# A change to a kernel

A Trainium2 kernel in Tile. Each change is traced through the code before it is run; then its result is given, and at the end why.

## The inputs

From the reference program:

~~~python
D_MODEL = 2048
BATCH = 1
SEQ = 256
DEPTH = 2
DEC_BATCH = 1
DEC_SEQ = 32
PAST_LEN = 256
CHUNK = 64
Q_BLOCK = 128
N_MIXERS = 2
N_RG = (DEPTH + 1) // 2
N_ATTN = DEPTH // 2
D_RNN = D_MODEL
RG_BLOCKS = 16
RG_BLK = D_RNN // RG_BLOCKS
RG_CONV_W = 4
RG_C = 8.0
N_HEADS = 8
HEAD_DIM = D_MODEL // (2 * N_HEADS)
D_ATT = 2 * N_HEADS * HEAD_DIM
D_FF = 5632
FFN_CONV_W = 3
EPS = 1e-6
NEG_INF = -1e30
kernel_name = "hybrid_rglru_diffattn_convffn_stream_step"
_drawn_inputs = setup_inputs
def setup_inputs(seed: int = 0) -> dict:
    key = jax.random.key(seed)
    ks = jax.random.split(key, 32)
    f32 = jnp.float32
    nrm = lambda k, shape, s: jax.random.normal(k, shape, f32) * s
    u_lam = jax.random.uniform(ks[13], (N_RG, D_RNN), f32, minval=0.9, maxval=0.999)
    return {
        "x_prompt": nrm(ks[0], (BATCH, SEQ, D_MODEL), 1.0),
        "x_sample": nrm(ks[1], (DEC_BATCH, DEC_SEQ, D_MODEL), 1.0),
        "state_rglru_conv": nrm(ks[2], (N_RG, DEC_BATCH, RG_CONV_W - 1, D_RNN), 1.0),
        "state_rglru_h": nrm(ks[3], (N_RG, DEC_BATCH, D_RNN), 0.5),
        "cache_attn_k": nrm(ks[4], (N_ATTN, DEC_BATCH, PAST_LEN, 2 * N_HEADS, HEAD_DIM), 1.0),
        "cache_attn_v": nrm(ks[5], (N_ATTN, DEC_BATCH, PAST_LEN, N_HEADS, 2 * HEAD_DIM), 1.0),
        "state_ffn_conv": nrm(ks[6], (DEPTH, DEC_BATCH, FFN_CONV_W - 1, 2 * D_FF), 1.0),
        "rg_norm": 1.0 + nrm(ks[7], (N_RG, D_MODEL), 0.02),
        "rg_w_in": nrm(ks[8], (N_RG, D_MODEL, 2 * D_RNN), D_MODEL ** -0.5),
        "rg_conv_w": nrm(ks[9], (N_RG, RG_CONV_W, D_RNN), RG_CONV_W ** -0.5),
        "rg_conv_b": nrm(ks[10], (N_RG, D_RNN), 0.01),
        "rg_gate_w": nrm(ks[11], (N_RG, RG_BLOCKS, RG_BLK, 2 * RG_BLK), RG_BLK ** -0.5),
        "rg_gate_b": nrm(ks[12], (N_RG, RG_BLOCKS, 2 * RG_BLK), 0.01),
        "rg_log_lambda": jnp.log(u_lam) - jnp.log1p(-u_lam),
        "rg_w_out": nrm(ks[14], (N_RG, D_RNN, D_MODEL), D_RNN ** -0.5),
        "at_norm": 1.0 + nrm(ks[15], (N_ATTN, D_MODEL), 0.02),
        "at_w_qkv": nrm(ks[16], (N_ATTN, D_MODEL, 3 * D_ATT), D_MODEL ** -0.5),
        "at_lambda": nrm(ks[17], (N_ATTN, 4, HEAD_DIM), 0.1),
        "at_subln": 1.0 + nrm(ks[18], (N_ATTN, 2 * HEAD_DIM), 0.02),
        "at_w_out": nrm(ks[19], (N_ATTN, D_ATT, D_MODEL), D_ATT ** -0.5),
        "ffn_norm": 1.0 + nrm(ks[20], (DEPTH, D_MODEL), 0.02),
        "ffn_w_up": nrm(ks[21], (DEPTH, D_MODEL, 2 * D_FF), D_MODEL ** -0.5),
        "ffn_conv_w": nrm(ks[22], (DEPTH, FFN_CONV_W, 2 * D_FF), FFN_CONV_W ** -0.5),
        "ffn_conv_b": nrm(ks[23], (DEPTH, 2 * D_FF), 0.01),
        "ffn_w_down": nrm(ks[24], (DEPTH, D_FF, D_MODEL), D_FF ** -0.5),
        "final_norm": 1.0 + nrm(ks[25], (D_MODEL,), 0.02),
    }
def setup_inputs(seed=0):
    import zlib
    import numpy as np
    out = dict(_drawn_inputs(seed))
    spreads = {}
    factors = {'rg_gate_b': 8.0,
     'at_norm': 2.732,
     'at_subln': 5.736,
     'ffn_conv_b': 4.666,
     'final_norm': 2.722}
    for name, (base, spread) in spreads.items():
        noise = np.random.default_rng([zlib.crc32(name.encode()), seed]).standard_normal(out[name].shape)
        drawn = base * np.exp(spread * noise) if base else spread * noise
        out[name] = __import__('jax').numpy.asarray(drawn.astype(out[name].dtype))
    for name, factor in factors.items():
        out[name] = (out[name] * factor).astype(out[name].dtype)
    return out
~~~

## The kernel

This version passes the check below. Parts that the changes do not touch are left out, as marked.

~~~python
import math
from contextlib import ExitStack
import numpy as np
import concourse.bacc as bacc
import concourse.bass as bass
import concourse.tile as tile
from concourse import bass_utils, mybir
from concourse.masks import make_identity
F32 = mybir.dt.float32
F32R = mybir.dt.float32r
I32 = mybir.dt.int32
AF = mybir.ActivationFunctionType
OP = mybir.AluOpType
AX = mybir.AxisListType
P = 128
D = 2048
NS, NP = 32, 256
T = NS + NP
KC = D // P
DFF = 5632
NF = DFF // P
HALF = NF // 2
NH = 8
EPS = 1e-6
NEG = -1e30
LAM0 = 0.8 - 0.6 * math.exp(-0.3 * 1)
SCALE = 128.0 ** -0.5
REC_W = 296
REC_N = 292
REC_P = 36
UP_W = 292
UP_N = 290
UP_P = 34
RG_COLS = {}
FF_COLS = {}
# ... lines 36 to 41 left out
N_RG = _cols(RG_COLS, [("norm", KC), ("cw", 4 * KC), ("cb", KC), ("gb", 2 * KC), ("ll", KC),
                       ("h0", KC), ("hist", 3 * KC), ("an", KC), ("sub", 2), ("fin", KC)])
N_FF = _cols(FF_COLS, [("n0", KC), ("n1", KC)]
             + [(f"{k}{l}", n * 2 * NF) for l in range(2) for k, n in (("w", 3), ("b", 1), ("h", 2))])
class Stream:
# ... lines 47 to 49 left out
        self.done = set()
        self.seq = 0
    def at(self, due, fn):
        self.pending.append((due, self.seq, fn))
        self.seq += 1
    def chain(self, base, *stages):
        if stages:
            lag, fn = stages[0]
            def run():
                fn()
                self.chain(base, *stages[1:])
            self.at(base + lag, run)
    def run_due(self, now):
        while True:
            ready = [e for e in self.pending if e[0] <= now]
# ... lines 65 to 69 left out
    def force(self, keys):
        while any(k not in self.done for k in keys):
            e = min(self.pending, key=lambda a: (a[0], a[1]))
            self.pending.remove(e)
            e[2]()
def trunk(ctx, tc, d, prefetch=5, ahead=3):
    nc = tc.nc
    S = Stream()
    const = ctx.enter_context(tc.tile_pool(name="const", bufs=1))
    main = ctx.enter_context(tc.tile_pool(name="main", bufs=1))
    wpool = ctx.enter_context(tc.tile_pool(name="wpool", bufs=4))
    com = ctx.enter_context(tc.tile_pool(name="com", bufs=2))
    pacc = ctx.enter_context(tc.tile_pool(name="pacc", bufs=4, space=bass.MemoryType.PSUM))
    psS = ctx.enter_context(tc.tile_pool(name="psS", bufs=1, space=bass.MemoryType.PSUM))
    psA = ctx.enter_context(tc.tile_pool(name="psA", bufs=2, space=bass.MemoryType.PSUM))
    x = [main.tile([P, T], F32, tag=f"x{c}", name=f"x{c}") for c in range(KC)]
    xh = [main.tile([P, T], F32R, tag=f"xh{c}", name=f"xh{c}") for c in range(KC)]
    xl = [main.tile([P, T], F32R, tag=f"xl{c}", name=f"xl{c}") for c in range(KC)]
    Hh = [main.tile([P, T], F32R, tag=f"Hh{c}", name=f"Hh{c}") for c in range(KC)]
    Hl = [main.tile([P, T], F32R, tag=f"Hl{c}", name=f"Hl{c}") for c in range(KC)]
    crg = const.tile([P, N_RG], F32, tag="crg", name="crg")
    cff = const.tile([P, N_FF], F32, tag="cff", name="cff")
    ones = const.tile([P, P], F32, tag="ones", name="ones")
    ident = const.tile([P, P], F32, tag="ident", name="ident")
    lam = const.tile([P, 4], F32, tag="lam", name="lam")
    spc = const.tile([P, 6, KC], F32, tag="spc", name="spc")
    subc = const.tile([P, 2], F32, tag="subc", name="subc")
    st_conv = const.tile([P, KC, 2, 3], F32, tag="st_conv", name="st_conv")
    st_h = const.tile([P, KC, 2], F32, tag="st_h", name="st_h")
    st_ff = const.tile([P, 2 * NF, 2, 2], F32, tag="st_ff", name="st_ff")
    recbuf = [const.tile([P, REC_W], F32, tag=f"rec{i}", name=f"rec{i}") for i in range(2)]
    upbuf = [const.tile([P, UP_W], F32, tag=f"up{i}", name=f"up{i}") for i in range(3)]
    def rg(name, i, n=1):
        o = RG_COLS[name][0] + i
        return crg[:, o:o + n]
    def ff(name, i, n=1):
        o = FF_COLS[name][0] + i
        return cff[:, o:o + n]
    def r32(t):
        return t.bitcast(F32)
    def split(hi, lo, src):
        nc.scalar.activation(hi, src, AF.Copy)
        nc.vector.tensor_sub(lo, src, r32(hi))
    def norm_hi(c, gcol):
        nc.scalar.activation(xh[c], x[c], AF.Copy, scale=gcol)
    def norm_lo(c, gcol, key):
        nc.vector.scalar_tensor_tensor(xl[c], x[c], gcol, r32(xh[c]), op0=OP.mult, op1=OP.subtract)
        S.done.add((key, c))
    acc_box = {}
    def norm_sq(c):
        sq = com.tile([P, T], F32, tag="sq", name="sq")
        nc.scalar.activation(sq, x[c], AF.Square)
        if c == 0:
            acc_box["a"] = com.tile([P, T], F32, tag="ssq", name="ssq", bufs=1)
            nc.gpsimd.tensor_copy(acc_box["a"], sq)
        else:
            nc.gpsimd.tensor_add(acc_box["a"], acc_box["a"], sq)
    def rsqrt_row(total, n, tag, bufs):
        v = com.tile([P, T], F32, tag="nv", name="nv", bufs=1)
        z = com.tile([P, T], F32, tag="nz", name="nz", bufs=1)
        y = com.tile([P, T], F32, tag=tag, name=tag, bufs=bufs)
        nc.vector.tensor_scalar(v, total, 1.0 / n, EPS, op0=OP.mult, op1=OP.add)
        nc.vector.tensor_scalar(y.bitcast(I32), v.bitcast(I32), -0.5, float(0x5F3759DF),
                                op0=OP.mult, op1=OP.add)
        for _ in range(3):
            nc.vector.tensor_mul(z, y, y)
            nc.vector.scalar_tensor_tensor(z, z, -0.5, v, op0=OP.mult, op1=OP.mult)
            nc.vector.scalar_tensor_tensor(y, z, 1.5, y, op0=OP.add, op1=OP.mult)
        return y
    rb_box = {}
    def norm_row(key):
        ps = psA.tile([P, 512], F32, tag="A", name="ssq_ps")
        nc.tensor.matmul(ps[:, :T], ones, acc_box["a"], start=True, stop=True)
        rb_box["r"] = rsqrt_row(ps[:, :T], D, "rb", 1)
        S.done.add((key, "r"))
    def evac_scaled(dst, ps, key):
        S.force([(key, "r")])
        nc.vector.tensor_mul(dst, ps, rb_box["r"][:, :ps.shape[-1]])
    def tile_units(src, m, k0, cuts, hi, lo, need, done):
        st = {"ps": None}
        out = []
        n = sum(cuts)
        a = 0
        for w in cuts:
            ks = list(range(a, a + w))
            out.append(dict(src=src[m, :, (k0 + a) * P:(k0 + a + w) * P], ks=ks, hi=hi, lo=lo, st=st,
                            first=a == 0, last=a + w == n, need=[need(k) for k in ks], done=done,
                            pre=None))
            a += w
        return out
    def phase(tiles, group):
        out = []
        head, rest = tiles[:group], tiles[group:]
        for i in range(max(len(t) for t in head)):
            for t in head:
                if i < len(t):
                    out.append(t[i])
        for t in rest:
            out += t
        S.units += out
        return out
    def residual_done(m, gcol, key, final):
        def done(i, ps):
            def s1():
                nc.vector.tensor_add(x[m], x[m], ps[:, :T])
                if final is None:
                    return
                if final:
                    norm_sq(m)
                    nc.scalar.activation(x[m], x[m], AF.Copy, scale=gcol)
                    S.done.add((key, m))
                    return
                norm_hi(m, gcol)
                norm_sq(m)
                S.at(i + 2, lambda: norm_lo(m, gcol, key))
            S.at(i + 1, s1)
            if final is not None and m == KC - 1:
                S.at(i + 3, lambda: norm_row(key))
        return done
    rgp_cm = tc.tile_pool(name="rgp", bufs=2)
    rgp = rgp_cm.__enter__()
    pools = {"rg": (rgp_cm, rgp)}
    lamb = rgp.tile([P, 4, P], F32, tag="lamb", name="lamb", bufs=1)
    rgs = {}
    gws = {}
    def gate_weights_load(g):
        raw = rgp.tile([P, 512], F32, tag="gwr", name="gwr", bufs=2)
        nc.sync.dma_start(raw, d["w_gate"][g])
        gws[g] = [raw]
    def gate_weights_split(g):
        hi = rgp.tile([P, 512], F32R, tag="gwh", name="gwh")
        lo = rgp.tile([P, 512], F32R, tag="gwl", name="gwl")
        split(hi, lo, gws[g][0])
        gws[g] = [hi, lo]
    def rec_done(n):
        def done(i, ps):
            buf = recbuf[n % 2]
            e = rgs[n] = {}
            g, k = n // 2, n % 2
            def s1():
                nc.gpsimd.tensor_copy(buf[:, 0:3], rg("hist", 3 * n, 3))
                S.force([("n0", "r")])
                rb = rb_box["r"]
                nc.vector.tensor_mul(buf[:, 3:35], ps[:, 0:NS], rb[:, 0:NS])
                nc.vector.tensor_mul(buf[:, 39:295], ps[:, NS:T], rb[:, NS:T])
                e["xc"] = rgp.tile([P, REC_N], F32, tag="xc", name="xc", bufs=3)
                nc.scalar.activation(e["xc"], buf[:, 0:REC_N], AF.Identity,
                                     scale=rg("cw", n), bias=rg("cb", n))
                nc.gpsimd.tensor_copy(st_conv[:, n, 0, :], buf[:, 292:295])
                nc.gpsimd.tensor_copy(st_conv[:, n, 1, :], buf[:, 32:35])
            def s2():
                for t in range(1, 4):
                    nc.vector.scalar_tensor_tensor(e["xc"], buf[:, t:t + REC_N], rg("cw", t * KC + n),
                                                   e["xc"], op0=OP.mult, op1=OP.add)
                e["h"] = rgp.tile([P, REC_N], F32R, tag="xch", name="xch")
                nc.scalar.activation(e["h"], e["xc"], AF.Copy)
                if k == 0:
                    gate_weights_split(g)
            def s3():
                e["l"] = rgp.tile([P, REC_N], F32R, tag="xcl", name="xcl")
                nc.vector.tensor_sub(e["l"], e["xc"], r32(e["h"]))
            def s4():
                gp = psS.tile([P, 2, 512], F32, tag="S", name="gate_ps")
                wh, wl = gws[g]
                for j in range(2):
                    c0 = (2 * k + j) * P
                    o = gp[:, j, :REC_N]
                    nc.tensor.matmul(o, wh[:, c0:c0 + P], e["h"], start=True, stop=False)
                    nc.tensor.matmul(o, wh[:, c0:c0 + P], e["l"], start=False, stop=False)
                    nc.tensor.matmul(o, wl[:, c0:c0 + P], e["h"], start=False, stop=True)
                r = rgp.tile([P, REC_N], F32, tag="r", name="r", bufs=2)
                e["i"] = rgp.tile([P, REC_N], F32, tag="ip", name="ip", bufs=4)
                nc.scalar.activation(r, gp[:, 0, :REC_N], AF.Sigmoid, bias=rg("gb", 2 * n))
                nc.scalar.activation(e["i"], gp[:, 1, :REC_N], AF.Sigmoid, bias=rg("gb", 2 * n + 1))
                e["t"] = rgp.tile([P, REC_N], F32, tag="t", name="t", bufs=4)
                nc.scalar.activation(e["t"], r, AF.Tanh, scale=spc[:, 0, n:n + 1])
                nc.gpsimd.tensor_mul(e["i"], e["i"], e["xc"])
            def s5():
                e["q"] = rgp.tile([P, REC_N], F32, tag="q", name="q", bufs=2)
                e["a"] = rgp.tile([P, REC_N], F32, tag="a", name="a", bufs=4)
                nc.vector.tensor_scalar(e["q"], e["t"], 1.0, None, op0=OP.add)
                nc.vector.reciprocal(e["q"], e["q"])
                nc.vector.tensor_scalar(e["a"], e["q"], 2.0, -1.0, op0=OP.mult, op1=OP.add)
                nc.gpsimd.tensor_mul(e["i"], e["i"], e["q"])
            stages = [(1, s1), (2, s2), (3, s3), (4, s4), (5, s5)]
            if k == 1:
                def s6():
                    for q in (n - 1, n):
                        u = rgs[q]
                        nc.scalar.activation(u["t"], u["t"], AF.Sqrt, scale=4.0)
                        nc.gpsimd.tensor_mul(u["i"], u["i"], u["t"])
                def s7(q):
                    def f():
                        u = rgs[q]
                        u["hs"] = rgp.tile([P, T], F32, tag="hs", name="hs", bufs=3)
                        nc.vector.tensor_tensor_scan(u["hs"][:, 0:NS], u["a"][:, 0:NS], u["i"][:, 0:NS],
                                                     rg("h0", q), op0=OP.mult, op1=OP.add)
                        nc.vector.tensor_tensor_scan(u["hs"][:, NS:T], u["a"][:, REC_P:REC_N],
                                                     u["i"][:, REC_P:REC_N], 0.0,
                                                     op0=OP.mult, op1=OP.add)
                        nc.gpsimd.tensor_copy(st_h[:, q, :], u["hs"][:, NS - 1:T:NP])
                        S.done.add(("hs", q))
                    return f
                stages += [(6, s6), (7, s7(n - 1)), (7, s7(n))]
            S.chain(i, *stages)
        return done
    def gate_done(n):
        def done(i, ps):
            e = {}
            k = n % 2
            def s1():
                e["y"] = rgp.tile([P, T], F32, tag="y", name="y", bufs=3)
                evac_scaled(e["y"], ps[:, :T], "n0")
            def s2():
                nc.scalar.activation(e["y"], e["y"], AF.Gelu_apprx_tanh)
            def s3():
                S.force([("hs", n)])
                nc.gpsimd.tensor_mul(e["y"], e["y"], rgs[n]["hs"])
            def s4():
                nc.scalar.activation(Hh[n], e["y"], AF.Copy)
            def s5():
                nc.vector.tensor_sub(Hl[n], e["y"], r32(Hh[n]))
                S.done.add(("H0", n))
            w = 0 if k else 2
            S.chain(i, (1, s1), (2 + w, s2), (3 + w, s3), (4 + w, s4), (4 + w, s5))
        return done
    ffx = {}
    def up_done(l, half, j, branch, pair):
        def done(i, ps):
            f = branch * NF + half * HALF + j
            key = f"n{2 * l + 1}"
            def s1():
                buf = pair.setdefault(("buf", branch), upbuf[ffx["n"] % 3])
                ffx["n"] += 1
                nc.gpsimd.tensor_copy(buf[:, 0:2], ff(f"h{l}", 2 * f, 2))
                S.force([(key, "r")])
                rb = rb_box["r"]
                nc.vector.tensor_mul(buf[:, 2:34], ps[:, 0:NS], rb[:, 0:NS])
                nc.vector.tensor_mul(buf[:, 36:292], ps[:, NS:T], rb[:, NS:T])
                c = pair[branch] = ffx["pool"].tile([P, UP_N], F32, tag=f"c{branch}", name="c")
                nc.scalar.activation(c, buf[:, 0:UP_N], AF.Identity,
                                     scale=ff(f"w{l}", f), bias=ff(f"b{l}", f))
                nc.gpsimd.tensor_copy(st_ff[:, f, 0, :], buf[:, 290:292])
                nc.gpsimd.tensor_copy(st_ff[:, f, 1, :], buf[:, 32:34])
            def s2():
                c, buf = pair[branch], pair[("buf", branch)]
                for t in range(1, 3):
                    nc.vector.scalar_tensor_tensor(c, buf[:, t:t + UP_N], ff(f"w{l}", t * 2 * NF + f), c,
                                                   op0=OP.mult, op1=OP.add)
            def s3():
                nc.scalar.activation(pair[0], pair[0], AF.Gelu_apprx_tanh)
            def s3b():
                h = pair["h"] = ffx["pool"].tile([P, T], F32, tag="h", name="h")
                g, u = pair[0], pair[1]
                nc.vector.tensor_mul(h[:, 0:NS], g[:, 0:NS], u[:, 0:NS])
                nc.vector.tensor_mul(h[:, NS:T], g[:, UP_P:UP_N], u[:, UP_P:UP_N])
                nc.scalar.activation(ffx["h"][j], h, AF.Copy)
            def s4():
                nc.vector.tensor_sub(ffx["l"][j], pair["h"], r32(ffx["h"][j]))
                S.done.add((("up", l, half), j))
            if branch == 0:
                S.chain(i, (1, s1), (2, s2), (3, s3))
            else:
                S.chain(i, (1, s1), (2, s2), (3, s3b), (4, s4))
        return done
    at = {}
    def head_cache_load(h):
        p = at["pool"]
        kr = p.tile([P, 2, NP], F32, tag="kr", name="kr", bufs=1)
        vr = p.tile([P, 2, NP], F32, tag="vr", name="vr", bufs=1)
        nc.sync.dma_start(kr, d["cache_k"][h])
        nc.sync.dma_start(vr, d["cache_v"][h])
        at[("cr", h)] = (kr, vr)
    def head_cache_split(h):
        p = at["pool"]
        kr, vr = at[("cr", h)]
        for nm, src in (("k", kr), ("v", vr)):
            hi = p.tile([P, 2, NP], F32R, tag=f"c{nm}h", name="ch", bufs=1)
            lo = p.tile([P, 2, NP], F32R, tag=f"c{nm}l", name="cl", bufs=1)
            split(hi, lo, src)
            at[("c" + nm, h)] = (hi, lo)
    def qk_done(h, which, j):
        def done(i, ps):
            e = {}
            def s1():
                if which == "q" and j == 0:
                    head_cache_load(h)
                p = at["pool"]
                e["f"] = p.tile([P, T], F32, tag="qkf", name="qkf", bufs=3)
                evac_scaled(e["f"], ps[:, :T], "n2")
                e["h"] = p.tile([P, T], F32R, tag=f"{which}h{j}", name="qkh", bufs=1)
                nc.scalar.activation(e["h"], e["f"], AF.Copy)
            def s2():
                p = at["pool"]
                e["l"] = p.tile([P, T], F32R, tag=f"{which}l{j}", name="qkl", bufs=1)
                nc.vector.tensor_sub(e["l"], e["f"], r32(e["h"]))
                at[(which, h, j)] = (e["h"], e["l"])
                if which == "k" and j == 0:
                    head_cache_split(h)
            S.chain(i, (1, s1), (2, s2))
            if which == "k":
                S.at(i + 3, lambda: nc.sync.dma_start(d["o_k"][2 * h + j], e["f"]))
                if j == 1:
                    S.chain(i, (4, lambda: scores(h)), (5, lambda: softmax(h)), (6, lambda: combine(h)),
                            (8, lambda: probs_t(h)), (9, lambda: probs_lo(h)))
        return done
    def mm3(o, a, b, start=True, stop=True):
        (ah, al), (bh, bl) = a, b
        nc.tensor.matmul(o, ah, bh, start=start, stop=False)
        nc.tensor.matmul(o, ah, bl, start=False, stop=False)
        nc.tensor.matmul(o, al, bh, start=False, stop=stop)
    def cut(pair, *sl):
        return tuple(t[sl] for t in pair)
    def scores(h):
        al = slice(None)
        sp = psS.tile([P, 2, 512], F32, tag="S", name="sc_ps")
        at[("sp", h)] = sp
        at[("ss", h)] = []
        for j in range(2):
            q, k = at[("q", h, j)], at[("k", h, j)]
            mm3(sp[:, j, 0:128], cut(q, al, slice(32, 160)), cut(k, al, slice(32, 160)))
            mm3(sp[:, j, 128:384], cut(q, al, slice(160, 288)), cut(k, al, slice(32, 288)))
            ss = psA.tile([P, 512], F32, tag="A", name="ss_ps")
            ck = cut(at[("ck", h)], al, j)
            mm3(ss[:, 0:256], cut(q, al, slice(0, 128)), ck)
            mm3(ss[:, 256:288], cut(q, al, slice(0, 128)), cut(k, al, slice(0, 32)))
            at[("ss", h)].append(ss)
        nc.vector.memset(sp[0:64, :, 64:128], NEG)
        nc.vector.memset(sp[0:64, :, 320:384], NEG)
    def softmax(h):
        p = at["pool"]
        sp, ss = at[("sp", h)], at[("ss", h)]
        mx = p.tile([P, 6], F32, tag="mx", name="mx")
        sm = p.tile([P, 6], F32, tag="sm", name="sm")
        mxs = p.tile([P, 2], F32, tag="mxs", name="mxs")
        sms = p.tile([P, 2], F32, tag="sms", name="sms")
        nc.vector.tensor_reduce(mx[:, 0:2], sp[:, :, 0:128], axis=AX.X, op=OP.max)
        nc.vector.tensor_reduce(mx[:, 2:4], sp[:, :, 128:384], axis=AX.X, op=OP.max)
        nc.vector.tensor_scalar(mx[:, 0:4], mx[:, 0:4], -SCALE, None, op0=OP.mult)
        for j in range(2):
            nc.vector.tensor_reduce(mxs[0:NS, j:j + 1], ss[j][0:NS, 0:T], axis=AX.X, op=OP.max)
        nc.vector.tensor_scalar(mxs[0:NS], mxs[0:NS], -SCALE, None, op0=OP.mult)
        pp = p.tile([P, 2, 384], F32, tag="pp", name="pp", bufs=1)
        pps = p.tile([P, 2, T], F32, tag="pps", name="pps", bufs=1)
        for b, (lo, hi) in enumerate(((0, 128), (128, 384))):
            for j in range(2):
                c = 2 * b + j
                nc.scalar.activation(pp[:, j, lo:hi], sp[:, j, lo:hi], AF.Exp, scale=SCALE,
                                     bias=mx[:, c:c + 1], accum_out=sm[:, c:c + 1])
        for j in range(2):
            nc.scalar.activation(pps[0:NS, j, :], ss[j][0:NS, 0:T], AF.Exp, scale=SCALE,
                                 bias=mxs[0:NS, j:j + 1], accum_out=sms[0:NS, j:j + 1])
        at[("p", h)] = (pp, pps, sm, sms)
    def combine(h):
        pp, pps, sm, sms = at[("p", h)]
        nc.vector.reciprocal(sm[:, 0:4], sm[:, 0:4])
        nc.vector.reciprocal(sms[0:NS], sms[0:NS])
        for c in (1, 3):
            nc.vector.tensor_scalar(sm[:, c:c + 1], sm[:, c:c + 1], lam[:, 3:4], None, op0=OP.mult)
        nc.vector.tensor_scalar(sms[0:NS, 1:2], sms[0:NS, 1:2], lam[0:NS, 3:4], None, op0=OP.mult)
        for b, (lo, hi) in enumerate(((0, 128), (128, 384))):
            nc.vector.tensor_scalar(pp[:, 0, lo:hi], pp[:, 0, lo:hi], sm[:, 2 * b:2 * b + 1], None,
                                    op0=OP.mult)
            nc.vector.scalar_tensor_tensor(pp[:, 0, lo:hi], pp[:, 1, lo:hi], sm[:, 2 * b + 1:2 * b + 2],
                                           pp[:, 0, lo:hi], op0=OP.mult, op1=OP.add)
        nc.vector.tensor_scalar(pps[0:NS, 0, :], pps[0:NS, 0, :], sms[0:NS, 0:1], None, op0=OP.mult)
        nc.vector.scalar_tensor_tensor(pps[0:NS, 0, :], pps[0:NS, 1, :], sms[0:NS, 1:2],
                                       pps[0:NS, 0, :], op0=OP.mult, op1=OP.add)
    def probs_t(h):
        p = at["pool"]
        pp, pps = at[("p", h)][:2]
        tp = psA.tile([P, 512], F32, tag="A", name="pt_ps")
        for b in range(2):
            nc.tensor.transpose(tp[:, 32 * b:32 * b + 32], pps[0:NS, 0, 128 * b:128 * b + 128],
                                ident[0:NS, 0:NS])
        for b in range(3):
            nc.tensor.transpose(tp[:, 64 + 128 * b:192 + 128 * b], pp[:, 0, 128 * b:128 * b + 128], ident)
        nc.tensor.transpose(tp[0:NS, 448:480], pps[0:NS, 0, 256:288], ident[0:NS, 0:NS])
        hi = p.tile([P, 480], F32R, tag="pth", name="pth", bufs=1)
        lo = p.tile([P, 480], F32R, tag="ptl", name="ptl", bufs=1)
        nc.scalar.activation(hi[:, 0:448], tp[:, 0:448], AF.Copy)
        nc.scalar.activation(hi[0:NS, 448:480], tp[0:NS, 448:480], AF.Copy)
        at[("pt", h)] = (hi, lo, tp)
    def probs_lo(h):
        hi, lo, tp = at[("pt", h)]
        nc.vector.tensor_sub(lo[:, 0:448], tp[:, 0:448], r32(hi)[:, 0:448])
        nc.vector.tensor_sub(lo[0:NS, 448:480], tp[0:NS, 448:480], r32(hi)[0:NS, 448:480])
        S.done.add(("pt", h))
    def v_done(h, e_):
        def done(i, ps):
            def s1():
                f = at["pool"].tile([P, T], F32, tag="vf", name="vf")
                evac_scaled(f, ps[:, :T], "n2")
                at[("vf", h, e_)] = f
            def s2():
                f = at[("vf", h, e_)]
                if e_ == 0:
                    for nm, w in (("v0", P), ("v1", P), ("vs", NS)):
                        for z in "hl":
                            at[(nm, h, z)] = at["pool"].tile([P, 256], F32R, tag=nm + z, name=nm + z, bufs=1)
                tp = psA.tile([P, 512], F32, tag="A", name="vt_ps")
                nc.tensor.transpose(tp[:, 0:128], f[:, 32:160], ident)
                nc.tensor.transpose(tp[:, 128:256], f[:, 160:288], ident)
                nc.tensor.transpose(tp[0:NS, 256:384], f[:, 0:32], ident)
                c = slice(128 * e_, 128 * e_ + 128)
                for nm, w, o in (("v0", P, 0), ("v1", P, 128), ("vs", NS, 256)):
                    hi, lo = at[(nm, h, "h")], at[(nm, h, "l")]
                    nc.scalar.activation(hi[0:w, c], tp[0:w, o:o + 128], AF.Copy)
                    nc.vector.tensor_sub(lo[0:w, c], tp[0:w, o:o + 128], r32(hi)[0:w, c])
            S.chain(i, (1, s1), (4 - e_, s2))
            S.at(i + 3, lambda: nc.sync.dma_start(d["o_v"][2 * h + e_], at[("vf", h, e_)]))
            if e_ == 1:
                S.chain(i, (7, lambda: av(h)), (9, lambda: subln(h)))
        return done
    def av(h):
        S.force([("pt", h)])
        p = at["pool"]
        pt = at[("pt", h)][:2]
        cv = at[("cv", h)]
        al = slice(None)
        at[("o", h)] = []
        sqs = []
        for e_ in range(2):
            c = slice(128 * e_, 128 * e_ + 128)
            o = psA.tile([P, 512], F32, tag="A", name="o_ps")
            v0 = tuple(at[("v0", h, z)][:, c] for z in "hl")
            v1 = tuple(at[("v1", h, z)][:, c] for z in "hl")
            vs = tuple(at[("vs", h, z)][0:NS, c] for z in "hl")
            mm3(o[:, 0:32], cut(cv, al, 0, c), cut(pt, al, slice(0, 32)), stop=False)
            mm3(o[:, 0:32], cut(cv, al, 1, c), cut(pt, al, slice(32, 64)), start=False, stop=False)
            mm3(o[:, 0:32], vs, cut(pt, slice(0, NS), slice(448, 480)), start=False)
            mm3(o[:, 32:160], v0, cut(pt, al, slice(64, 192)))
            mm3(o[:, 160:288], v0, cut(pt, al, slice(192, 320)), stop=False)
            mm3(o[:, 160:288], v1, cut(pt, al, slice(320, 448)), start=False)
            sq = p.tile([P, T], F32, tag="osq", name="osq")
            nc.scalar.activation(sq, o[:, :T], AF.Square)
            os_ = p.tile([P, T], F32, tag="os", name="os")
            nc.scalar.activation(os_, o[:, :T], AF.Copy, scale=subc[:, e_:e_ + 1])
            at[("o", h)].append(os_)
            sqs.append(sq)
        nc.gpsimd.tensor_add(sqs[0], sqs[0], sqs[1])
        at[("osq", h)] = sqs[0]
    def subln(h):
        ps = psA.tile([P, 512], F32, tag="A", name="osq_ps")
        nc.tensor.matmul(ps[:, :T], ones, at[("osq", h)], start=True, stop=True)
        r = rsqrt_row(ps[:, :T], 256, "ro", 1)
        for e_ in range(2):
            c = 2 * h + e_
            os_ = at[("o", h)][e_]
            nc.vector.tensor_mul(os_, os_, r)
            split(Hh[c], Hl[c], os_)
            S.done.add(("H1", c))
    def need_of(key):
        return lambda k: (key, k)
    tiles = []
    for g in range(KC // 2):
        for n in (2 * g, 2 * g + 1):
            tiles.append(tile_units(d["w_in"], KC + n, 0, [8, 8], xh, xl, need_of("n0"), rec_done(n)))
            if n % 2 == 0:
                tiles[-1][0]["load"] = (lambda g=g: gate_weights_load(g))
        for n in (2 * g, 2 * g + 1):
            tiles.append(tile_units(d["w_in"], n, 0, [8, 8], xh, xl, need_of("n0"), gate_done(n)))
    phase(tiles, 4)
    def open_pool(name, old):
        def f():
            if old:
                cm = pools.pop(old)[0]
                cm.__exit__(None, None, None)
            cm = tc.tile_pool(name=name, bufs=2)
            pools[name] = (cm, cm.__enter__())
        return f
    phase([tile_units(d["w_rg_out"], m, 0, [8, 8], Hh, Hl, need_of("H0"),
                           residual_done(m, ff("n0", m), "n1", False)) for m in range(KC)], 4)
    def ffn(l, nkey_next, gnext, final, old):
        name = f"ffn{l}"
        def begin():
            open_pool(name, old)()
            p = pools[name][1]
            ffx["pool"] = p
            ffx["n"] = 0
            ffx["h"] = Hh + [p.tile([P, T], F32R, tag=f"Hh{c}", name="Hhx", bufs=1) for c in range(KC, HALF)]
            ffx["l"] = Hl + [p.tile([P, T], F32R, tag=f"Hl{c}", name="Hlx", bufs=1) for c in range(KC, HALF)]
            for b in upbuf:
                nc.gpsimd.memset(b[:, 34:36], 0.0)
        for half in range(2):
            tiles = []
            for j in range(HALF):
                pair = {}
                for br in range(2):
                    m = br * NF + half * HALF + j
                    tiles.append(tile_units(d[f"w_up{l}"], m, 0, [8, 8], xh, xl, need_of(f"n{2 * l + 1}"),
                                            up_done(l, half, j, br, pair)))
            us = phase(tiles, 4 if half == 0 else 1)
            if half == 0:
                us[0]["pre"] = begin
            hi, lo = LazyList(ffx, "h"), LazyList(ffx, "l")
            phase([tile_units(d[f"w_dn{l}"], m, half * HALF, [8, 7, 7], hi, lo, need_of(("up", l, half)),
                              residual_done(m, gnext(m), nkey_next, None if half == 0 else final))
                   for m in range(KC)], 4)
    class LazyList:
        def __init__(self, box, key):
            self.box, self.key = box, key
        def __getitem__(self, i):
            return self.box[self.key][i]
# ... lines 574 to 578 left out
    tiles = []
    for h in range(NH):
# ... lines 581 to 584 left out
        for e_ in range(2):
            tiles.append(tile_units(d["w_qkv"], 2 * KC + 2 * h + e_, 0, [8, 8], xh, xl, need_of("n2"),
                                    v_done(h, e_)))
    ua = phase(tiles, 4)
    ua[0]["pre"] = attn_begin
    phase([tile_units(d["w_at_out"], m, 0, [8, 6, 2] if m < 4 else [8, 8], Hh, Hl, need_of("H1"),
                      residual_done(m, ff("n1", m), "n3", False)) for m in range(KC)], 4)
    ffn(1, "n4", lambda m: rg("fin", m), True, "attn")
    units = S.units
    def load(u):
        u["raw"] = wpool.tile([P, 1024], F32, tag="wr", name="wr", bufs=4)
        n = len(u["ks"]) * P
        nc.sync.dma_start(u["raw"][:, :n], u["src"])
        if u.get("load"):
            u["load"]()
    def cutw(u):
        n = len(u["ks"]) * P
        u["wh"] = wpool.tile([P, 1024], F32R, tag="wh", name="wh")
        u["wl"] = wpool.tile([P, 1024], F32R, tag="wl", name="wl")
        split(u["wh"][:, :n], u["wl"][:, :n], u["raw"][:, :n])
    nc.vector.memset(ones, 1.0)
    for b in recbuf:
        nc.gpsimd.memset(b, 0.0)
    nc.sync.dma_start(crg, d["p_rg"])
    nc.sync.dma_start(x[0], d["x"][0])
    load(units[0])
# ... lines 611 to 633 left out
        o, e, s, s2, q, _ = (spc[:, i, :] for i in range(6))
        nc.scalar.activation(e, l, AF.Abs)
        nc.scalar.activation(e, e, AF.Exp, scale=-1.0)
# ... lines 637 to 661 left out
    def rg_states():
        nc.scalar.dma_start(d["o_conv"], st_conv.rearrange("p c s r -> p (c s r)"))
        nc.scalar.dma_start(d["o_h"], st_h.rearrange("p c s -> p (c s)"))
    S.at(rg_end, rg_states)
    dma_ptr, cut_ptr = 3, 2
    for i, u in enumerate(units):
# ... lines 668 to 677 left out
        if u["first"]:
            u["st"]["ps"] = pacc.tile([P, 512], F32, tag="acc", name="acc")
        ps = u["st"]["ps"]
# ... lines 681 to 697 left out
    for cm, _ in list(pools.values())[::-1]:
        cm.__exit__(None, None, None)
def build(arrays, outs):
    nc = bacc.Bacc("TRN2", target_bir_lowering=False, num_devices=1)
    d = {}
    for k, a in arrays.items():
        d[k] = nc.dram_tensor(k, a.shape, mybir.dt.from_np(a.dtype), kind="ExternalInput").ap()
    for k, s in outs.items():
        d[k] = nc.dram_tensor(k, s, F32, kind="ExternalOutput").ap()
    with tile.TileContext(nc) as tc, ExitStack() as ctx:
        with tc.manual_schedule():
            trunk(ctx, tc, d)
    nc.finalize()
    return nc
def vec(a):
    a = a.reshape(-1, a.shape[-1] // P, P)
    return a.transpose(2, 0, 1).reshape(P, -1)
def rows(a):
    a = a.reshape(a.shape[0], -1, P)
    return a.transpose(2, 1, 0).reshape(P, -1)
def weight(a):
    k, m = a.shape
    return np.ascontiguousarray(
        a.reshape(k // P, P, m // P, P).transpose(2, 1, 0, 3)).reshape(m // P, P, k)
def kernel(x_prompt, x_sample, state_rglru_conv, state_rglru_h, cache_attn_k, cache_attn_v,
# ... lines 723 to 729 left out
    a["p_rg"] = np.ascontiguousarray(np.concatenate([
        vec(g["rg_norm"]), vec(g["rg_conv_w"][0]), vec(g["rg_conv_b"]),
        rows(g["rg_gate_b"][0].reshape(KC, 2, P).transpose(1, 0, 2).reshape(2, D)),
        vec(g["rg_log_lambda"]), vec(g["state_rglru_h"][0]), rows(g["state_rglru_conv"][0, 0]),
        vec(g["at_norm"]), vec(g["at_subln"]), vec(g["final_norm"][None])], axis=1))
    parts = [vec(g["ffn_norm"][0:1]), vec(g["ffn_norm"][1:2])]
    for l in range(2):
        parts += [vec(g["ffn_conv_w"][l]), vec(g["ffn_conv_b"][l:l + 1]), rows(g["state_ffn_conv"][l, 0])]
    a["p_ff"] = np.ascontiguousarray(np.concatenate(parts, axis=1))
    a["p_lam"] = np.ascontiguousarray(g["at_lambda"][0])
    a["w_gate"] = np.ascontiguousarray(
        g["rg_gate_w"][0].reshape(KC // 2, 2, P, 256).transpose(0, 2, 1, 3)).reshape(KC // 2, P, 512)
    a["w_in"] = weight(g["rg_w_in"][0])
    a["w_rg_out"] = weight(g["rg_w_out"][0])
    a["w_qkv"] = weight(g["at_w_qkv"][0])
    a["w_at_out"] = weight(g["at_w_out"][0])
    for l in range(2):
        a[f"w_up{l}"] = weight(g["ffn_w_up"][l])
        a[f"w_dn{l}"] = weight(g["ffn_w_down"][l])
    a["cache_k"] = np.ascontiguousarray(
        g["cache_attn_k"][0, 0].reshape(NP, NH, 2, P).transpose(1, 3, 2, 0))
    a["cache_v"] = np.ascontiguousarray(
        g["cache_attn_v"][0, 0].reshape(2, P, NH, 256).transpose(2, 1, 0, 3))
# ... lines 753 to 771 left out
~~~

## The check

Each version is built for the chip and then run in the instruction-level simulator with its race detector on. The run must end, and the outputs must be finite and agree with the reference within bounds. A version can fail by a data race, a semaphore race, a deadlock, NaN or inf, wrong values, a read of memory that it has not written, or a refusal by the build. The simulator fills memory that was never written with NaN and refuses most reads of bytes that still belong to an earlier tile. Tile gives a tile its slot at its first write; tiles of one tag take their slots in the order in which the code first writes them, while other ready work may be reordered; a deadlock over slots is found when the kernel is built.

## Change 1, to the kernel above

~~~diff
--- before.py
+++ after.py
@@ -124,17 +124,23 @@
             nc.gpsimd.tensor_copy(acc_box["a"], sq)
         else:
             nc.gpsimd.tensor_add(acc_box["a"], acc_box["a"], sq)
-    def rsqrt_row(total, n, tag, bufs):
-        v = com.tile([P, T], F32, tag="nv", name="nv", bufs=1)
-        z = com.tile([P, T], F32, tag="nz", name="nz", bufs=1)
+    def rsqrt_steps(total, n, tag, bufs):
+        v = com.tile([P, T], F32, tag="nv" + tag, name="nv", bufs=1)
+        z = com.tile([P, T], F32, tag="nz" + tag, name="nz", bufs=1)
         y = com.tile([P, T], F32, tag=tag, name=tag, bufs=bufs)
-        nc.vector.tensor_scalar(v, total, 1.0 / n, EPS, op0=OP.mult, op1=OP.add)
-        nc.vector.tensor_scalar(y.bitcast(I32), v.bitcast(I32), -0.5, float(0x5F3759DF),
-                                op0=OP.mult, op1=OP.add)
-        for _ in range(3):
+        def guess():
+            nc.vector.tensor_scalar(v, total, 1.0 / n, EPS, op0=OP.mult, op1=OP.add)
+            nc.vector.tensor_scalar(y.bitcast(I32), v.bitcast(I32), -0.5, float(0x5F3759DF),
+                                    op0=OP.mult, op1=OP.add)
+        def better():
             nc.vector.tensor_mul(z, y, y)
             nc.vector.scalar_tensor_tensor(z, z, -0.5, v, op0=OP.mult, op1=OP.mult)
             nc.vector.scalar_tensor_tensor(y, z, 1.5, y, op0=OP.add, op1=OP.mult)
+        return y, guess, better, better, better
+    def rsqrt_row(total, n, tag, bufs):
+        y, *steps = rsqrt_steps(total, n, tag, bufs)
+        for f in steps:
+            f()
         return y
     rb_box = {}
     def norm_row(key):
@@ -192,20 +198,20 @@
     lamb = rgp.tile([P, 4, P], F32, tag="lamb", name="lamb", bufs=1)
     rgs = {}
     gws = {}
-    def gate_weights_load(g):
-        raw = rgp.tile([P, 512], F32, tag="gwr", name="gwr", bufs=2)
-        nc.sync.dma_start(raw, d["w_gate"][g])
-        gws[g] = [raw]
-    def gate_weights_split(g):
-        hi = rgp.tile([P, 512], F32R, tag="gwh", name="gwh")
-        lo = rgp.tile([P, 512], F32R, tag="gwl", name="gwl")
-        split(hi, lo, gws[g][0])
-        gws[g] = [hi, lo]
+    def gate_weights_load(n):
+        raw = rgp.tile([P, 256], F32, tag="gwr", name="gwr")
+        nc.sync.dma_start(raw, d["w_gate"][n])
+        gws[n] = raw
+    def gate_weights_split(n):
+        hi = rgp.tile([P, 256], F32R, tag="gwh", name="gwh")
+        lo = rgp.tile([P, 256], F32R, tag="gwl", name="gwl")
+        split(hi, lo, gws[n])
+        gws[n] = (hi, lo)
     def rec_done(n):
         def done(i, ps):
             buf = recbuf[n % 2]
             e = rgs[n] = {}
-            g, k = n // 2, n % 2
+            k = n % 2
             def s1():
                 nc.gpsimd.tensor_copy(buf[:, 0:3], rg("hist", 3 * n, 3))
                 S.force([("n0", "r")])
@@ -221,47 +227,51 @@
                 for t in range(1, 4):
                     nc.vector.scalar_tensor_tensor(e["xc"], buf[:, t:t + REC_N], rg("cw", t * KC + n),
                                                    e["xc"], op0=OP.mult, op1=OP.add)
+            def s3():
                 e["h"] = rgp.tile([P, REC_N], F32R, tag="xch", name="xch")
                 nc.scalar.activation(e["h"], e["xc"], AF.Copy)
-                if k == 0:
-                    gate_weights_split(g)
-            def s3():
+                gate_weights_split(n)
+            def s4():
                 e["l"] = rgp.tile([P, REC_N], F32R, tag="xcl", name="xcl")
                 nc.vector.tensor_sub(e["l"], e["xc"], r32(e["h"]))
-            def s4():
+            def s6():
                 gp = psS.tile([P, 2, 512], F32, tag="S", name="gate_ps")
-                wh, wl = gws[g]
+                e["gp"] = gp
+                wh, wl = gws[n]
                 for j in range(2):
-                    c0 = (2 * k + j) * P
+                    c0 = j * P
                     o = gp[:, j, :REC_N]
                     nc.tensor.matmul(o, wh[:, c0:c0 + P], e["h"], start=True, stop=False)
                     nc.tensor.matmul(o, wh[:, c0:c0 + P], e["l"], start=False, stop=False)
                     nc.tensor.matmul(o, wl[:, c0:c0 + P], e["h"], start=False, stop=True)
+            def s7():
+                gp = e["gp"]
                 r = rgp.tile([P, REC_N], F32, tag="r", name="r", bufs=2)
                 e["i"] = rgp.tile([P, REC_N], F32, tag="ip", name="ip", bufs=4)
                 nc.scalar.activation(r, gp[:, 0, :REC_N], AF.Sigmoid, bias=rg("gb", 2 * n))
                 nc.scalar.activation(e["i"], gp[:, 1, :REC_N], AF.Sigmoid, bias=rg("gb", 2 * n + 1))
                 e["t"] = rgp.tile([P, REC_N], F32, tag="t", name="t", bufs=4)
                 nc.scalar.activation(e["t"], r, AF.Tanh, scale=spc[:, 0, n:n + 1])
+                e["q"] = rgp.tile([P, REC_N], F32, tag="q", name="q", bufs=2)
+                nc.scalar.activation(e["q"], e["t"], AF.Copy, bias=1.0)
                 nc.gpsimd.tensor_mul(e["i"], e["i"], e["xc"])
-            def s5():
-                e["q"] = rgp.tile([P, REC_N], F32, tag="q", name="q", bufs=2)
+            def s8():
+                nc.vector.reciprocal(e["q"], e["q"])
+                nc.gpsimd.tensor_mul(e["i"], e["i"], e["q"])
+            def s9():
                 e["a"] = rgp.tile([P, REC_N], F32, tag="a", name="a", bufs=4)
-                nc.vector.tensor_scalar(e["q"], e["t"], 1.0, None, op0=OP.add)
-                nc.vector.reciprocal(e["q"], e["q"])
-                nc.vector.tensor_scalar(e["a"], e["q"], 2.0, -1.0, op0=OP.mult, op1=OP.add)
-                nc.gpsimd.tensor_mul(e["i"], e["i"], e["q"])
-            stages = [(1, s1), (2, s2), (3, s3), (4, s4), (5, s5)]
+                nc.scalar.activation(e["a"], e["q"], AF.Copy, scale=2.0, bias=-1.0)
+            stages = [(1, s1), (2, s2), (3, s3), (4, s4), (6, s6), (7, s7), (8, s8), (9, s9)]
             if k == 1:
-                def s6():
+                def s10():
                     for q in (n - 1, n):
                         u = rgs[q]
                         nc.scalar.activation(u["t"], u["t"], AF.Sqrt, scale=4.0)
                         nc.gpsimd.tensor_mul(u["i"], u["i"], u["t"])
-                def s7(q):
+                def s11(q):
                     def f():
                         u = rgs[q]
-                        u["hs"] = rgp.tile([P, T], F32, tag="hs", name="hs", bufs=3)
+                        u["hs"] = rgp.tile([P, T], F32, tag="hs", name="hs", bufs=4)
                         nc.vector.tensor_tensor_scan(u["hs"][:, 0:NS], u["a"][:, 0:NS], u["i"][:, 0:NS],
                                                      rg("h0", q), op0=OP.mult, op1=OP.add)
                         nc.vector.tensor_tensor_scan(u["hs"][:, NS:T], u["a"][:, REC_P:REC_N],
@@ -270,7 +280,7 @@
                         nc.gpsimd.tensor_copy(st_h[:, q, :], u["hs"][:, NS - 1:T:NP])
                         S.done.add(("hs", q))
                     return f
-                stages += [(6, s6), (7, s7(n - 1)), (7, s7(n))]
+                stages += [(10, s10), (11, s11(n - 1)), (12, s11(n))]
             S.chain(i, *stages)
         return done
     def gate_done(n):
@@ -278,7 +288,7 @@
             e = {}
             k = n % 2
             def s1():
-                e["y"] = rgp.tile([P, T], F32, tag="y", name="y", bufs=3)
+                e["y"] = rgp.tile([P, T], F32, tag="y", name="y", bufs=4)
                 evac_scaled(e["y"], ps[:, :T], "n0")
             def s2():
                 nc.scalar.activation(e["y"], e["y"], AF.Gelu_apprx_tanh)
@@ -291,7 +301,7 @@
                 nc.vector.tensor_sub(Hl[n], e["y"], r32(Hh[n]))
                 S.done.add(("H0", n))
             w = 0 if k else 2
-            S.chain(i, (1, s1), (2 + w, s2), (3 + w, s3), (4 + w, s4), (4 + w, s5))
+            S.chain(i, (1, s1), (2 + w, s2), (3 + w, s3), (4 + w, s4), (5 + w, s5))
         return done
     ffx = {}
     def up_done(l, half, j, branch, pair):
@@ -340,14 +350,12 @@
         nc.sync.dma_start(kr, d["cache_k"][h])
         nc.sync.dma_start(vr, d["cache_v"][h])
         at[("cr", h)] = (kr, vr)
-    def head_cache_split(h):
+    def head_cache_split(h, nm):
         p = at["pool"]
-        kr, vr = at[("cr", h)]
-        for nm, src in (("k", kr), ("v", vr)):
-            hi = p.tile([P, 2, NP], F32R, tag=f"c{nm}h", name="ch", bufs=1)
-            lo = p.tile([P, 2, NP], F32R, tag=f"c{nm}l", name="cl", bufs=1)
-            split(hi, lo, src)
-            at[("c" + nm, h)] = (hi, lo)
+        hi = p.tile([P, 2, NP], F32R, tag=f"c{nm}h", name="ch", bufs=1)
+        lo = p.tile([P, 2, NP], F32R, tag=f"c{nm}l", name="cl", bufs=1)
+        split(hi, lo, at[("cr", h)][nm == "v"])
+        at[("c" + nm, h)] = (hi, lo)
     def qk_done(h, which, j):
         def done(i, ps):
             e = {}
@@ -364,14 +372,16 @@
                 e["l"] = p.tile([P, T], F32R, tag=f"{which}l{j}", name="qkl", bufs=1)
                 nc.vector.tensor_sub(e["l"], e["f"], r32(e["h"]))
                 at[(which, h, j)] = (e["h"], e["l"])
-                if which == "k" and j == 0:
-                    head_cache_split(h)
+                if which == "q" and j == 1:
+                    head_cache_split(h, "k")
             S.chain(i, (1, s1), (2, s2))
             if which == "k":
                 S.at(i + 3, lambda: nc.sync.dma_start(d["o_k"][2 * h + j], e["f"]))
                 if j == 1:
-                    S.chain(i, (4, lambda: scores(h)), (5, lambda: softmax(h)), (6, lambda: combine(h)),
-                            (8, lambda: probs_t(h)), (9, lambda: probs_lo(h)))
+                    lags = (5, 6, 8, 11, 12) if h < NH - 1 else (4, 5, 6, 8, 9)
+                    S.chain(i, *[(t, lambda f=f: f(h)) for t, f in
+                                 zip(lags, (scores, softmax, combine, probs_t, probs_lo))])
+                    S.at(i + 3, lambda: head_cache_split(h, "v"))
         return done
     def mm3(o, a, b, start=True, stop=True):
         (ah, al), (bh, bl) = a, b
@@ -476,10 +486,11 @@
                     hi, lo = at[(nm, h, "h")], at[(nm, h, "l")]
                     nc.scalar.activation(hi[0:w, c], tp[0:w, o:o + 128], AF.Copy)
                     nc.vector.tensor_sub(lo[0:w, c], tp[0:w, o:o + 128], r32(hi)[0:w, c])
-            S.chain(i, (1, s1), (4 - e_, s2))
+            S.chain(i, (1, s1), ((6 - e_ if h < NH - 1 else 4 - e_), s2))
             S.at(i + 3, lambda: nc.sync.dma_start(d["o_v"][2 * h + e_], at[("vf", h, e_)]))
             if e_ == 1:
-                S.chain(i, (7, lambda: av(h)), (9, lambda: subln(h)))
+                lags = (9, 11) if h < NH - 1 else (6, 7)
+                S.chain(i, (lags[0], lambda: av(h)), (lags[1], lambda: subln(h, i + lags[1])))
         return done
     def av(h):
         S.force([("pt", h)])
@@ -509,26 +520,34 @@
             sqs.append(sq)
         nc.gpsimd.tensor_add(sqs[0], sqs[0], sqs[1])
         at[("osq", h)] = sqs[0]
-    def subln(h):
+    def subln(h, now):
         ps = psA.tile([P, 512], F32, tag="A", name="osq_ps")
         nc.tensor.matmul(ps[:, :T], ones, at[("osq", h)], start=True, stop=True)
-        r = rsqrt_row(ps[:, :T], 256, "ro", 1)
-        for e_ in range(2):
-            c = 2 * h + e_
-            os_ = at[("o", h)][e_]
-            nc.vector.tensor_mul(os_, os_, r)
-            split(Hh[c], Hl[c], os_)
-            S.done.add(("H1", c))
+        r, *steps = rsqrt_steps(ps[:, :T], 256, "ro", 1)
+        def out():
+            for e_ in range(2):
+                nc.vector.tensor_mul(at[("o", h)][e_], at[("o", h)][e_], r)
+                nc.scalar.activation(Hh[2 * h + e_], at[("o", h)][e_], AF.Copy)
+        def out_lo():
+            for e_ in range(2):
+                c = 2 * h + e_
+                nc.vector.tensor_sub(Hl[c], at[("o", h)][e_], r32(Hh[c]))
+                S.done.add(("H1", c))
+        steps += [out, out_lo]
+        steps[0]()
+        lags = (1, 2, 4, 5, 6) if h < NH - 1 else (0, 0, 0, 0, 0)
+        S.chain(now, *zip(lags, steps[1:]))
     def need_of(key):
         return lambda k: (key, k)
     tiles = []
-    for g in range(KC // 2):
+    for g in range(KC // 2 + 1):
         for n in (2 * g, 2 * g + 1):
-            tiles.append(tile_units(d["w_in"], KC + n, 0, [8, 8], xh, xl, need_of("n0"), rec_done(n)))
-            if n % 2 == 0:
-                tiles[-1][0]["load"] = (lambda g=g: gate_weights_load(g))
-        for n in (2 * g, 2 * g + 1):
-            tiles.append(tile_units(d["w_in"], n, 0, [8, 8], xh, xl, need_of("n0"), gate_done(n)))
+            if n < KC:
+                tiles.append(tile_units(d["w_in"], KC + n, 0, [8, 8], xh, xl, need_of("n0"), rec_done(n)))
+                tiles[-1][1]["load"] = (lambda n=n: gate_weights_load(n))
+        for n in (2 * g - 2, 2 * g - 1):
+            if n >= 0:
+                tiles.append(tile_units(d["w_in"], n, 0, [8, 8], xh, xl, need_of("n0"), gate_done(n)))
     phase(tiles, 4)
     def open_pool(name, old):
         def f():
@@ -737,8 +756,7 @@
         parts += [vec(g["ffn_conv_w"][l]), vec(g["ffn_conv_b"][l:l + 1]), rows(g["state_ffn_conv"][l, 0])]
     a["p_ff"] = np.ascontiguousarray(np.concatenate(parts, axis=1))
     a["p_lam"] = np.ascontiguousarray(g["at_lambda"][0])
-    a["w_gate"] = np.ascontiguousarray(
-        g["rg_gate_w"][0].reshape(KC // 2, 2, P, 256).transpose(0, 2, 1, 3)).reshape(KC // 2, P, 512)
+    a["w_gate"] = np.ascontiguousarray(g["rg_gate_w"][0])
     a["w_in"] = weight(g["rg_w_in"][0])
     a["w_rg_out"] = weight(g["rg_w_out"][0])
     a["w_qkv"] = weight(g["at_w_qkv"][0])
~~~

### Trace

1. The hunks in order.
 - `rsqrt_steps`: com tags become `nvrb`, `nzrb`, `nvro`, `nzro`, one buffer each. Steps are returned as closures.
 - Gate weights: per `n`, [128, 256], tags `gwr`, `gwh`, `gwl`, two slots each.
 - `rec_done`: `xch` is now written in s3 (lag 3), `xcl` in s4 (lag 4), matmuls in s6 (lag 6), PSUM readers in s7 (lag 7), then s8, s9, s10, s11. `hs` gets 4 slots.
 - `gate_done`: `y` gets 4 slots, s5 one lag later.
 - `head_cache_split`: k and v are split at different times.
 - `qk_done`, `v_done`, `subln`: new lags.
 - Tile list: the recurrent pair now runs one pair ahead of its gate tiles; each weight load hangs on unit 1 of its tile.
 - Host: `w_gate` is [16, 128, 256].

2. Shapes first. `rg_gate_w[0]` is (16, 128, 256), so `d["w_gate"][n]` fills `raw` exactly. `c0 = j * P` picks columns 0:128 and 128:256, the same halves that the old 512-wide layout held at `(2 * k + j) * P`. This closes with `wh, wl = gws[n]`.

3. Is `AF.Copy` with `bias=1.0` the same arithmetic? ScalarE computes `func(scale * in + bias)`, per the Trainium skill's page ScalarE: Activation LUTs, and that page allows immediates. q = t + 1, then its reciprocal, then 2q - 1: the same values as the removed VectorE lines. `e["q"]` is written in s7 before s8 reads it.

4. Attention lags, with the last unit of k1 at K, v0 ends at K+2 and v1 at K+4. Scores K+5, softmax K+6, v transposes K+8 and K+9, `probs_t` K+11, `probs_lo` K+12, `av` K+13, `subln` K+15. Both `ss` tiles of tag A are read by K+6, before the next A tile. `pt_ps` lives from 11 to 12 with nothing of its tag between. The two slots suffice.
 `cv` has one slot: the next split is at K+12+3 = K+15, after `av` at K+13. The k split for the next head comes at K+10, after scores at K+5. `kr` is reloaded at K+7, after the v split at K+3.

5. `subln` for head 6 with v1 ending at V: `out` V+16, `out_lo` V+17; head 7's `av` is at V+12+6 = V+18, so both `os` tiles are finished. Five lags meet five entries of `steps[1:]`. `ro` is next written at V+19 and last read at V+16. No fault in this part.

6. Now the recurrent phase at its start. For g = 0 the second loop runs n = -2, -1 and `if n >= 0` drops both. The list begins rec0, rec1, rec2, rec3, gate0, gate1. `phase(tiles, 4)` takes `head = tiles[:4]` and interleaves units: unit 0 to 3 are the first halves of rec0 to rec3, units 4, 5, 6, 7 their second halves. The old list put rec0, rec1, gate0, gate1 in that group, so only two recurrent tiles finished close together. Now four finish at i = 4, 5, 6, 7.

7. Stage dues from `S.chain(i, *stages)`:
 rec0 (i=4): s1 5, s2 6, s3 7, s4 8, s6 10, s7 11.
 rec1 (i=5): s1 6, s2 7, s3 8, s4 9, s6 11, s7 12.
 rec2 (i=6): s1 7, s2 8, s3 9, s4 10, s6 12.
 rec3 (i=7): s1 8, s2 9, s3 10, s4 11.

8. Does `xc` with `bufs=3` hold? s1 writes it by `nc.scalar.activation(e["xc"], ...)`: slot 0 at 5, slot 1 at 6, slot 2 at 7. rec3's s1 at 8 is the fourth tile and needs slot 0. rec0's last read of that slot is `nc.gpsimd.tensor_mul(e["i"], e["i"], e["xc"])` in s7, due 11. That multiplication needs `e["i"]`, produced by the Sigmoid activation of s7, also on ScalarE and emitted after rec3's activation.

9. The cycle: rec3's ScalarE write of `xc` waits for slot 0; slot 0 waits for the GpSimd multiplication; that waits for rec0's Sigmoid; the Sigmoid stands behind rec3's write on ScalarE. ScalarE's queue is strict FIFO, as the Trainium skill's PSUM page states, and the body is traced under `tc.manual_schedule()`, so the code order is the queue order.

10. Could `S.force([("n0", "r")])` save it? A force pops the pending entry of lowest due, and rec0's s7 is pushed only after its s6 has run. During rec0's s1 nothing of rec0's later stages is pending. In rec3's s1 the force would come ahead of the `xc` write, but only if ("n0", "r") is still missing, and rec0's s1 already forced that key. `run_due` is partly left out; its printed condition is `e[0] <= now`, which cannot make a stage due 11 ready at 8.

11. Other tags show the same shape. `xch` has two slots: rec2's s3 at 9 wants rec0's slot, still to be read by rec0's matmuls at 10. That ScalarE write of `xch` waits on matmuls placed later. `gwh` and `gwl` repeat it. `gate_ps` has one slot, and rec1's s6, pushed at 9 with due 11, has a lower sequence number than rec0's s7, pushed at 10 with due 11.
 A middle trip is sound: recurrent tiles end at t, t+2, t+8; the third `xch` is at t+11, readers at t+6 and t+8. Only the opening group fails, and it is always executed.

12. Space. The rg pool shrinks: 6144 bytes leave through the gate weights, 2304 come back in `hs` and `y`, and com gains 2304.
 In attention the 2304 is a plain gain. Padded to 32 bytes: main 92160, const 14656, wpool 49152, com 10368, attention tags 4096 + 8192 + 3456 + 9216 + 256 + 3072 + 2304 + 3840 + 2304 + 6144 + 4608 = 47488. The sum is 213824 against 212992 for 208 KiB. That is 832 bytes over, but `attn_begin` is left out and the SBUF page gives the usable size as approximate, so this is a second suspicion and not a proof.

13. Ranking. The slot cycle on `xc`, `xch` and `gate_ps` lies in the first eight units and holds on every schedule that keeps the written order. The space excess belongs to a later pool and rests on a margin under 1 KiB. The forecast is a deadlock over slots, found when the kernel is built.

Verdict before the run: it deadlocks (chance of passing: 5 in 100).

### Result

The version was refused by the build.

~~~text
ValueError: Not enough space for pool "attn" with 46.375 kb per partition, max_allocated=0 in MemoryType.SB. There was 45.40625 kb per partition left
  Pool allocated at kernel.py:558
  line 773, in kernel: nc = build(a, outs)
  line 726, in build: with tile.TileContext(nc) as tc, ExitStack() as ctx:
~~~

## Trying a fix

Step 12 found this: its attention tags sum to 47488 bytes, the message's 46.375 kb. The 45.40625 kb left is 46496 bytes, so 992 are missing. The per-caller tags `nvro` and `nzro` added 2304; both callers can share `nv` and `nz`.

~~~diff
--- before.py
+++ after.py
@@ -126,6 +126,6 @@
             nc.gpsimd.tensor_add(acc_box["a"], acc_box["a"], sq)
     def rsqrt_steps(total, n, tag, bufs):
-        v = com.tile([P, T], F32, tag="nv" + tag, name="nv", bufs=1)
-        z = com.tile([P, T], F32, tag="nz" + tag, name="nz", bufs=1)
+        v = com.tile([P, T], F32, tag="nv", name="nv", bufs=1)
+        z = com.tile([P, T], F32, tag="nz", name="nz", bufs=1)
         y = com.tile([P, T], F32, tag=tag, name=tag, bufs=bufs)
         def guess():
~~~

The patch returns 2304 bytes, so 48800 are left against 47488. Sharing is safe in order: the n2 row precedes every `subln`, and the n3 row follows the output projection, which needs all H1. Successive heads' spread steps also do not overlap. The open risk is the slot cycle on `xc` in the opening group, which the space refusal may have hidden; it weighs heavily. Chance of passing: 45 in 100.

The patched version deadlocked.

~~~text
DeadlockException: Deadlock detected!
Tile gwr_278 (needed by I-279, InstDMACopy from kernel.py::203) is waiting for a slot of tag 'gwr' (without tag= or offset=, a tile's tag is its name) of pool 'rgp' (bufs=2); all of that tag's slots are held by gwr_237, gwr_241.
If the tiles on a line above must be live at the same time, raise bufs= for their tag or give some of them another tag.
  line 773, in kernel: nc = build(a, outs)
  line 726, in build: with tile.TileContext(nc) as tc, ExitStack() as ctx:
~~~

### A second try, on top of the first

The pool now fits; the slot fault hidden behind that refusal shows, though on `gwr`, which steps 8 to 11 did not name. The message's `gwr_278` is likely rec2's weight copy; `gwr_237` and `gwr_241` are rec0's and rec1's. With group 4 rec2's copy hangs on unit 6 and, with prefetch 5, likely enters the sync queue near i=1. Rec0's slot is read first by `gate_weights_split` at 7. Raw weights for unit 7 queue behind the copy, and their ScalarE split is likely written before that gate split: a cycle. The change made copies per n with two slots and put four recurrent tiles first. Four `gwr` slots supply the copies. Steps 8 to 11 still hold at group 4: rec3's `xch`, rec1's matmuls and rec0's PSUM readers also close a cycle. Group 2 spaces those stages; a fourth `xc` covers rec3 at 8 against rec0 at 9.

~~~diff
--- before.py
+++ after.py
@@ -200,5 +200,5 @@
     gws = {}
     def gate_weights_load(n):
-        raw = rgp.tile([P, 256], F32, tag="gwr", name="gwr")
+        raw = rgp.tile([P, 256], F32, tag="gwr", name="gwr", bufs=4)
         nc.sync.dma_start(raw, d["w_gate"][n])
         gws[n] = raw
@@ -219,5 +219,5 @@
                 nc.vector.tensor_mul(buf[:, 3:35], ps[:, 0:NS], rb[:, 0:NS])
                 nc.vector.tensor_mul(buf[:, 39:295], ps[:, NS:T], rb[:, NS:T])
-                e["xc"] = rgp.tile([P, REC_N], F32, tag="xc", name="xc", bufs=3)
+                e["xc"] = rgp.tile([P, REC_N], F32, tag="xc", name="xc", bufs=4)
                 nc.scalar.activation(e["xc"], buf[:, 0:REC_N], AF.Identity,
                                      scale=rg("cw", n), bias=rg("cb", n))
@@ -549,5 +549,5 @@
             if n >= 0:
                 tiles.append(tile_units(d["w_in"], n, 0, [8, 8], xh, xl, need_of("n0"), gate_done(n)))
-    phase(tiles, 4)
+    phase(tiles, 2)
     def open_pool(name, old):
         def f():
~~~

Recurrent tiles now end at 2, 3, 5, 7. `xch` writes at 8 and 10 follow matmuls at 8 and 9; the fifth gate copy is issued near 8, after the split at 5. The pool grows by 3232 bytes to 47872 of 48800. The main risk is the left-out prologue: unit 2 instead of unit 4 first needs x chunks 8 to 15. Rec1's matmuls are also written before rec0's PSUM readers, on different engines. Chance of passing: 77 in 100.

The patched version passed the check.

The run confirms that the three hunks together build and pass; they were not tested apart, and the patched version was not run on a chip. They cure the slot wait, since the early gate copies get slots of their own. The queue position with prefetch 5 was guessed from left-out lines. The patch gives up the opening interleave over four accumulators. The loads hung by `tiles[-1][1]["load"]` could be another place to mend the `gwr` wait, by issuing them later. It would leave the cycles on `xc` and `xch` at group 4.

## Why change 1 failed

Two rules decide the case. A pool must fit beside the pools still open: `com` stays open throughout, so its two extra tags also count against a pool opened much later. The gate-weight bytes saved in `rgp` do not help there, because `open_pool` has closed that pool by then. The old margin of 1312 bytes protected the kernel.

The second rule is that a slot is free only after its tile's last use, and under `tc.manual_schedule()`, where no other slot of the tag can come free, that use must not stand behind work that waits for the new tile. Before the change one load served two recurrent tiles. The loads hung on units 0, 8 and 16, so the third load, the first to reuse a slot, came long after the first split at 6. The change hung one load on each recurrent tile and put four such tiles first, so the third came with unit 6.

On a chip. The build refuses this version, so no program exists and nothing reaches a chip.

The trace in hindsight. Step 12 had the first cause and step 13 set it aside as belonging "to a later pool". Its 47488 is exact; its excess of 832 differs by 160 from the true 992. Step 13 assumed that the deadlock would be met first, but nothing printed puts a slot deadlock ahead of a pool that does not fit. The old total by its own sum, 211520, against the new 213824 showed the change crossing about 208 KiB.

The forecast of a deadlock in the opening group was right in kind: with the space restored, a deadlock was reported, though on `gwr`. Its place in the opening group is inferred from the low tile numbers and the order of the loads. The trace followed compute tiles and passed over the DMA into two slots. The `xc` cycle of steps 8 and 9 follows from the printed stages but no run reported it, and the patched version removes it together with the other. Step 11's `gate_ps` overlap is no cycle by itself. Neither is rec2's `xch` wait, nor its wait on `gwh` and `gwl`, since rec0's matmuls do not wait for anything behind these writes on ScalarE. The cycle closes only through rec3: its `xch` write at 10 waits for rec1's matmuls at 11, these wait for rec0's Sigmoid reads, and those reads stand behind rec3's write on ScalarE.

To carry over. When a change adds bytes to a pool, by a new tag, more slots or a larger tile, add them to the total of every pool that is open together with it and compare old and new totals with the limit. When it reorders tiles, follow each tag round to a cycle, those filled by DMA included. One fault does not clear the other: mend both before expecting a pass.
